# A change to a kernel

A Trainium2 kernel in raw Bass. Each change is traced through the code before it is run; then its result is given, and at the end why.

## The inputs

From the reference program:

~~~python
D_MODEL = 2048
BATCH = 1
SEQ = 256
DEPTH = 1
DEC_BATCH = 8
DEC_SEQ = 4
PAST_LEN = 2048
PAGE_SIZE = 128
SSM_EXPAND = 2
D_INNER = SSM_EXPAND * D_MODEL
HEAD_DIM = 64
SSM_HEADS = D_INNER // HEAD_DIM
N_GROUPS = 8
HEADS_PER_GROUP = SSM_HEADS // N_GROUPS
D_STATE = 128
CONV_WIDTH = 4
CONV_DIM = D_INNER + 2 * N_GROUPS * D_STATE
CHUNK = 128
S5_WIDTH = D_MODEL
S5_GROUP = 16
S5_GROUPS = S5_WIDTH // S5_GROUP
S5_STATE = 64
D_FF = ((8 * D_MODEL // 3 + 255) // 256) * 256
EPS = 1e-6
OFF_XBC = D_INNER
OFF_DT = OFF_XBC + CONV_DIM
OFF_U = OFF_DT + SSM_HEADS
OFF_GA = OFF_U + S5_WIDTH
OFF_GB = OFF_GA + D_MODEL
IN_DIM = OFF_GB + D_MODEL
kernel_name = 'hybrid_ssd_s5_gated_decoder_step'
~~~

The reference program's inputs, by name, type and shape:

~~~text
x_prompt: float32 [1, 256, 2048]
x_sample: float32 [8, 4, 2048]
state_ssm: float32 [1, 8, 64, 64, 128]
state_conv: float32 [1, 8, 3, 6144]
state_s5_re: float32 [1, 8, 128, 64]
state_s5_im: float32 [1, 8, 128, 64]
norm_mix_pre: float32 [1, 2048]
norm_mix_post: float32 [1, 2048]
norm_ffn_pre: float32 [1, 2048]
norm_ffn_post: float32 [1, 2048]
w_in: float32 [1, 2048, 16448]
conv_w: float32 [1, 4, 6144]
conv_b: float32 [1, 6144]
dt_bias: float32 [1, 64]
a_log: float32 [1, 64]
d_ssm: float32 [1, 64]
norm_ssm: float32 [1, 4096]
w_ssm_out: float32 [1, 4096, 2048]
s5_lambda_re: float32 [1, 128, 64]
s5_lambda_im: float32 [1, 128, 64]
s5_log_dt: float32 [1, 128]
s5_b_re: float32 [1, 128, 64, 16]
s5_b_im: float32 [1, 128, 64, 16]
s5_c_re: float32 [1, 128, 16, 64]
s5_c_im: float32 [1, 128, 16, 64]
s5_d: float32 [1, 2048]
w_glu: float32 [1, 2048, 4096]
w_out: float32 [1, 2048, 2048]
w_ffn_up: float32 [1, 2048, 11264]
w_ffn_down: float32 [1, 5632, 2048]
~~~

## The kernel

This version passes the check below. Parts that the changes do not touch are left out, as marked.

~~~python
from contextlib import ExitStack
import numpy as np
import concourse.bass as bass
from concourse import mybir
F32 = mybir.dt.float32
F32R = mybir.dt.float32r
ALU = mybir.AluOpType
ACT = mybir.ActivationFunctionType
ds = bass.ds
P = 128
D_MODEL = 2048
SEQ = 256
DB = 8
DL = 4
T = SEQ + DB * DL
TOK = [(0, 128), (128, 128), (256, 32)]
# ... lines 17 to 19 left out
NG = 8
HG = HEADS // NG
NS = 128
# ... lines 23 to 27 left out
D_FF = 5632
EPS = 1e-6
OFF_XBC = D_INNER
OFF_B = OFF_XBC + D_INNER
# ... lines 32 to 35 left out
KT = D_MODEL // P
# ... lines 37 to 39 left out
FT = D_FF // P
XR = 3 + SEQ + DB * (3 + DL)
XO = XR - 3
PAIRS = S5G // 2
NK = T // DL
PB = 8
# ... lines 46 to 55 left out
C_TAIL = C_IT1 + 28 * 7
C_GATE = C_TAIL + 20
C_GLU = C_GATE + 64
C_OUT = C_GLU + 64
C_UP = C_OUT + 32
# ... lines 61 to 80 left out
SHARED = {
# ... lines 82 to 86 left out
    'tbd_zero': ('dec_raw', 1), 'bbar_ready': ('a_exp', 1), 'u2_landed': ('x_landed', 48),
    'skip_landed': ('params_landed', 192), 's5_states_turned': ('x_rms', 2), 's5_states_ready': ('x_rstd', 2),
# ... lines 89 to 105 stand in the diff
NAMES = ['x_prompt', 'x_sample', 'state_ssm', 'state_conv', 'state_s5_re', 'state_s5_im',
         'norm_mix_pre', 'norm_mix_post', 'norm_ffn_pre', 'norm_ffn_post', 'w_in', 'conv_w', 'conv_b',
# ... lines 108 to 110 left out
OUTS = [('y_prompt', (1, SEQ, D_MODEL)), ('y_sample', (DB, DL, D_MODEL)),
# ... lines 112 to 123 left out
def build(nc, a, o):
    w_in = a['w_in'][0]
    w_ssm_out = a['w_ssm_out'][0]
    w_glu = a['w_glu'][0]
# ... lines 128 to 135 stand in the diff
    u_dram = nc.dram_tensor("u_scratch", (D_MODEL, DL * NK), F32, kind="Internal").ap()
    y5_dram = nc.dram_tensor("y5_scratch", (D_MODEL, DL * NK), F32, kind="Internal").ap()
    base = 16512
    top = nc.sbuf_usable_end
    used = {}
    def sb(name, shape, dt, at):
        n = 4
        for s in shape[1:]:
            n *= s
        end = (at + n + 31) // 32 * 32
        assert end <= top, (name, end, top)
        used[name] = (at, end)
        return nc.alloc_sbuf_tensor_at(name, list(shape), dt, offset=at), end
    at = base
    ident, at = sb("ident", [P, P], F32, at)
    ones, at = sb("ones", [P, P], F32, at)
    tri, at = sb("tri", [P, P], F32, at)
    btri, at = sb("btri", [32, 32], F32, at)
    bones, at = sb("bones", [32, 32], F32, at)
    bmask, at = sb("bmask", [96, DB], F32, at)
    eps1, at = sb("eps1", [P, 4], F32, at)
    sel, at = sb("sel", [P, 32], F32, at)
# ... lines 158 to 164 stand in the diff
    gcv, at = sb("gcv", [P, 5, 6], F32, at)
    gnv, at = sb("gnv", [P, 2, 4], F32, at)
    rstd, at = sb("rstd", [P, T], F32, at)
    sst, at = sb("sst", [P, T], F32, at)
    raw, at = sb("raw", [P, RING, 1024], F32, at)
    ring_raw_at = used["raw"][0]
    w_hi, at = sb("w_hi", [P, RING, 1024], F32R, at)
    w_lo, at = sb("w_lo", [P, RING, 1024], F32R, at)
    h_at = at
    h_hi, at = sb("h_hi", [P, KT, T], F32R, at)
    h_lo, at = sb("h_lo", [P, KT, T], F32R, at)
    free_at = at
    N_PRE, N_POST, N_FPRE, N_FPOST, V_CB, V_CW, V_NS, V_D5 = 0, 16, 32, 48, 64, 112, 304, 336
    ya, at = sb("ya", [P, KT, T], F32, at)
    ya_end = at
    y_hi, at = sb("y_hi", [P, 4, T], F32R, at)
    y_lo, at = sb("y_lo", [P, 4, T], F32R, at)
    craw, at = sb("craw", [P, 2, XR + 1], F32, at)
    cacc, at = sb("cacc", [P, 2, XO], F32, at)
    hist, at = sb("hist", [P, 6, 24], F32, at)
    cnew, at = sb("cnew", [P, 6, 27], F32, at)
    xc, at = sb("xc", [P, 2, 6, T], F32, at)
    zs, at = sb("zs", [P, 2, 4, T], F32, at)
    ssd_at = at
    xdt, at = sb("xdt", [P, 3, 512], F32, at)
    xw, at = sb("xw", [P, 4, 512], F32, at)
    btok, at = sb("btok", [P, 3, NS], F32, at)
    bm, at = sb("bm", [96, DB, NS], F32R, at)
    xws, _ = sb("xws", [96, 512], F32R, used["xw"][0] + 2 * 2048)
    bst, _ = sb("bst", [96, NS], F32R, used["btok"][0] + 2 * 4 * NS)
    cbm, at = sb("cbm", [P, T], F32, at)
    abc, at = sb("abc", [P, HG, T], F32, at)
    ee, at = sb("ee", [P, 4, 160], F32, at)
    ht, at = sb("ht", [P, 512], F32, at)
    offe, at = sb("offe", [P, 512], F32, at)
    yb, at = sb("yb", [P, 4, T], F32, at)
    h0, at = sb("h0", [P, 4, 4, NS], F32, at)
    h0t, at = sb("h0t", [P, 2, 512], F32, at)
    cst, _ = sb("cst", [24, 768], F32, used["h0t"][0])
    cout, at = sb("cout", [27, 768], F32, at)
    pout, at = sb("pout", [P, 512], F32, at)
    cth = craw[:, :, 3:3 + XO]
    th = craw[:, :, 3:3 + T]
    at = ssd_at
    xnat, at = sb("xnat", [P, 3, D_MODEL], F32, at)
    xts, at = sb("xts", [P, 3, T], F32, at)
    hf, at = sb("hf", [P, 3, T], F32, at)
    vraw, at = sb("vraw", [P, 4, P], F32, at)
    rowv, at = sb("rowv", [P, 3, HEADS], F32, at)
    dw, at = sb("dw", [P, 7, 3 * HEADS], F32, at)
    sx, at = sb("sx", [P, 4], F32, at)
    dtT, at = sb("dtT", [HEADS, T], F32, at)
    acsT, at = sb("acsT", [HEADS, T], F32, at)
    eacT, at = sb("eacT", [HEADS, T - P], F32, at)
    x_sq, _ = sb("x_sq", [P, D_MODEL], F32, h_at)
    at = used["ya"][0]
    qbd, at = sb("qbd", [P, 2, PB, P], F32, at)
    qbd2, at = sb("qbd2", [P, 2, PB, P], F32, at)
    pw5, at = sb("pw5", [P, 2, PB, P], F32, at)
    tm5, at = sb("tm5", [P, 2, 512], F32, at)
    en5, at = sb("en5", [P, 9, 2, PAIRS], F32, at)
    assert at <= used["xc"][0]
    x_at = used["xc"][0]
    u2, _ = sb("u2", [P, PAIRS, NK], F32, x_at)
    bbt, _ = sb("bbt", [P, 3, PAIRS, S5C], F32, x_at)
    uo, _ = sb("uo", [P, 2, T], F32, used["u2"][1] - 2 * T * 4)
    assert used["uo"][0] >= used["zs"][0] and used["uo"][1] <= used["zs"][0] + 4 * T * 4
    gs5, at = sb("gs5", [P, PAIRS, S5C], F32, used["u2"][1])
    sh5, at = sb("sh5", [P, 3, P], F32, at)
    bb5, at = sb("bb5", [P, 2, PAIRS, S5C], F32, at)
    assert used["bb5"][0] >= used["xdt"][0] and at <= used["xws"][0]
    ct5, at = sb("ct5", [P, 2, PAIRS, S5C], F32, at)
    pq5, at = sb("pq5", [P, 2, DL, PAIRS], F32, at)
    gth, at = sb("gth", [P, 2, T], F32, at)
    st5, at = sb("st5", [P, 72, 2, PAIRS], F32, top // 32 * 32 - 72 * 2 * PAIRS * 4)
    assert used["st5"][0] >= used["gth"][1] and used["gth"][1] >= used["abc"][0]
    cn5, at = sb("cn5", [P, 2, 8, P], F32, used["gth"][1])
    assert at <= used["abc"][1]
    sn5, at = sb("sn5", [PAIRS, 2, DB, P], F32, used["st5"][1] - 2 * DB * P * 4)
    assert used["sn5"][0] >= used["h0t"][0]
    pr5, at = sb("pr5", [P, 14, PAIRS], F32, used["craw"][0])
    ln5, at = sb("ln5", [PAIRS, 3, P], F32, at)
    ldt, at = sb("ldt", [PAIRS, 2], F32, at)
    assert used["ln5"][0] >= used["cacc"][0] and at <= used["cnew"][0]
    scr5, _ = sb("scr5", [P, 2, 2 * PAIRS], F32, used["cm"][0])
    rt5, _ = sb("rt5", [P, 2, P], F32, used["cm"][0])
    po5, at = sb("po5", [P, 2, DL, PAIRS], F32, used["tokv"][0])
    a4x, at = sb("a4x", [P, 2, PAIRS], F32, at)
    lam, at = sb("lam", [P, 3, PAIRS], F32, at)
    assert at <= used["tokv"][1]
    dd5, _ = sb("dd5", [P, PAIRS, S5C], F32, used["bb5"][0])
    tbd, _ = sb("tbd", [P, 2, PB, P], F32, used["pw5"][0])
    fin5, at = sb("fin5", [P, 2, 9, PAIRS], F32, used["ct5"][0])
    tmf, at = sb("tmf", [P, 9, PAIRS], F32, at)
    assert at <= used["ct5"][1]
    fo5, at = sb("fo5", [PAIRS, 18, P], F32, used["tbd"][0])
    assert at <= used["en5"][0]
    yt5, _ = sb("yt5", [P, KT, T], F32, used["u2"][0])
    gsq, at = sb("gsq", [P, 2, T], F32, used["bb5"][0])
    gar, at = sb("gar", [P, 2, T], F32, at)
    assert at <= used["bb5"][1]
    v_hi, at = sb("v_hi", [P, KT, T], F32R, used["st5"][0])
    v_lo, at = sb("v_lo", [P, KT, T], F32R, at)
    mixb, at = sb("mixb", [P, 4, 3, T], F32, used["ya"][0])
# ... lines 269 to 286 stand in the diff
        s0, s1, s2, s3 = side
        sems = {}
        def sem(name):
            name, _ = SHARED.get(name, (name, 0))
            if name not in sems:
                sems[name] = ctx.enter_context(nc.semaphore(name))
            return sems[name]
# ... lines 294 to 300 stand in the diff
        freed = sem("acc_freed")
        def reach(name, v):
            return sem(name), v + SHARED.get(name, (name, 0))[1]
        def wait(eng, name, v):
            if not isinstance(v, int) or v > 0:
                eng.wait_ge(*reach(name, v))
# ... lines 307 to 321 left out
        def _(sp):
            for c, (t0, n) in enumerate(TOK[:2]):
                sp.dma_start(xnat[:, c, :], a['x_prompt'][0, t0:t0 + n, :]).then_inc(sem("x_landed"), 16)
            sp.dma_start(xnat[0:32, 2, :], a['x_sample'].rearrange("b t d -> (b t) d")).then_inc(sem("x_landed"), 16)
            def load(c, q, slot, src, n=1024, two=False):
                if not isinstance(c, int) or c >= RING:
                    sp.wait_ge(lo_ready, c - (RING - 1))
                dst = raw[:, slot, 0:n]
                if two:
                    dst = dst.rearrange("p (t s n) -> p t s n", t=n // 256, s=2)
                    halves = [(dst[:, :, k, :], src[:, :, k, :]) for k in range(2)]
                else:
                    dst = dst.rearrange("p (t n) -> p t n", n=src.shape[-1])
                    halves = [(dst[:, 0:2], src[:, 0:2]), (dst[:, 2:], src[:, 2:])]
                for to, of in halves:
                    sp.dma_start(to, of).then_inc(landed[slot], 16)
            def rows(w, kc):
                return w[kc * 512:(kc + 1) * 512, :].rearrange("(t p) n -> p t n", p=P)
            def rows2(w, kc):
                return w[kc * 512:(kc + 1) * 512, :].rearrange("(t p) (s n) -> p t s n", p=P, s=2)
# ... lines 342 to 357 left out
                sp.wait_ge(sem("conv_rows_ready"), n + 1)
# ... lines 359 to 538 left out
            with sp.Fori(1, 4) as i:
                for b in range(4):
                    glu_chunks(i * 4 + b)
                    if b == 0:
                        sp.wait_ge(*reach("merged", i * 4 - 4))
                        mix_load(i * 4 - 1, 3)
                    else:
                        sp.wait_ge(*reach("merged", i * 4 + (b - 4)))
# ... lines 547 to 583 stand in the diff
            for m, v in ((ident, 0.0), (ones, 1.0), (tri, 1.0), (btri, 1.0), (bones, 1.0), (bmask, 1.0), (sh5, None)):
# ... lines 585 to 587 left out
            pool.affine_select(out=ident[:, :], in_=ident[:, :], compare_op=ALU.not_equal, fill=1.0,
# ... lines 589 to 636 left out
        def _(act):
            copy = lambda out, in_, **k: nc.scalar.activation(out, in_, ACT.Copy, **k)
# ... lines 639 to 646 left out
            for k, nm in enumerate(('dt_bias', 'a_log', 'd_ssm')):
                act.dma_start(rowv[:, k, :], a[nm].to_broadcast([P, HEADS])).then_inc(pl, 16)
            act.wait_ge(sem("x_landed"), 48)
            for c, (t0, n) in enumerate(TOK):
                wait(act, "x_squared", c)
                nc.scalar.activation(x_sq[0:n, :], xnat[0:n, c, :], ACT.Square, accum_out=sx[0:n, c:c + 1]).then_inc(sem("x_squared"), 1)
            act.wait_ge(sem("x_squared"), 3)
            act.wait_ge(sem("masks_made"), 26)
            nc.scalar.activation(sx[:, 0:2], sx[:, 0:2], ACT.Sqrt, scale=1.0 / D_MODEL, bias=eps1[:, 0:1]).then_inc(sem("x_rms"), 1)
            nc.scalar.activation(sx[0:32, 2:3], sx[0:32, 2:3], ACT.Sqrt, scale=1.0 / D_MODEL, bias=eps1[0:32, 0:1]).then_inc(sem("x_rms"), 1)
            act.wait_ge(sem("x_rstd_spread"), 1)
            copy(rstd[:, :], s3[:, 0:T]).then_inc(sem("rstd_copied"), 1)
# ... lines 659 to 669 stand in the diff
            act.wait_ge(sem("h_scaled"), KT)
            copy(h_hi[:, KT - 1, :], hf[:, (KT - 1) % 3, :]).then_inc(sem("h_rounded"), 1)
            def split(c, q, slot, n=1024):
                act.wait_ge(landed[slot], q * 32 + 32)
                if not isinstance(c, int) or c >= RING:
                    act.wait_ge(multiplied, c - (RING - 1))
                copy(w_hi[:, slot, 0:n], raw[:, slot, 0:n]).then_inc(hi_ready, 1)
            def split_at(g, t):
                split(chunk_at(g, t) + LEAD, quarter(g, t + LEAD), (t + LEAD) % 4)
            def conv_in(k, n, c_last, par):
                act.wait_ge(multiplied, c_last + 1)
# ... lines 681 to 685 left out
                src = acc_of(par, 8 + k // 2)[k % 2]
# ... lines 687 to 691 left out
                act.wait_ge(sem("conv_vectors"), n + 1)
                nc.scalar.activation(cacc[:, b, :], craw[:, b, 0:XO], ACT.Identity, bias=gcv[:, 0, k:k + 1],
                                     scale=gcv[:, 1, k:k + 1]).then_inc(sem("conv_tap0"), 1)
# ... lines 695 to 715 left out
                        act.wait_ge(sem("b_turned"), g + 1)
# ... lines 717 to 719 left out
                        copy(bst[32:64, :], s0[0:32, 256:384]).then_inc(sem("btok_ready"), 1)
                    if t == 5:
                        act.wait_ge(sem("xw_ready"), g * 4 + 4)
# ... lines 723 to 725 left out
                        act.wait_ge(sem("ht_ready"), g + 1)
# ... lines 727 to 739 left out
                        act.wait_ge(sem("y_gated"), g + 1)
# ... lines 741 to 743 left out
                            copy(y_hi[:, i, :], yb[:, i, :], scale=gnv[:, 0, i:i + 1]).then_inc(sem("y_rounded"), 1)
# ... lines 745 to 749 left out
                        act.wait_ge(sem("history_turned"), n + 1)
# ... lines 751 to 766 left out
                        copy(cout[:, 512:768], s3[0:27, 0:256]).then_inc(sem("conv_rows_ready"), 1)
# ... lines 768 to 782 left out
            act.wait_ge(sem("acs_turned"), 1)
            copy(acsT[:, :], s1[0:HEADS, 0:T]).then_inc(sem("acs_copied"), 1)
            nc.scalar.activation(eacT[:, :], s1[0:HEADS, P:T], ACT.Exp).then_inc(sem("acs_copied"), 1)
            act.wait_ge(sem("acs_copied"), 2)
# ... lines 787 to 817 left out
            def norm(k, scale, eps, summed=None):
                act.wait_ge(*reach(*(summed or ("squares_summed", min(k, 3)))))
                act.activation(rstd[:, :], s0[:, 0:T], ACT.Sqrt, scale=scale, bias=eps1[:, eps:eps + 1]).then_inc(sem("rms_ready"), 1)
            def splits(k, c0, t):
                act_c = k * 4 + (c0 + t + LEAD)
                split(act_c, k + (c0 + t + LEAD) // 4, (t + LEAD) % 4)
# ... lines 824 to 830 left out
                    act.wait_ge(sem("heads_ready"), NG)
# ... lines 832 to 917 left out
                    copy(v_hi[:, feature_tile(i), :], yt5[:, i, :]).then_inc(sem("v_rounded"), 1)
# ... lines 919 to 968 left out
            def glu(k, b):
# ... lines 970 to 973 left out
                nc.scalar.activation(gl[:, b, 0, :], acc[2 * ((129 + b) % 2) + 1][:, 0:T], ACT.Tanh, scale=0.25).then_inc(sem("glu_tanh"), 1)
                act.wait_ge(*reach("glu_summed", k + 1))
                copy(mg_hi[:, ds(k, 1), :].rearrange("p o t -> p (o t)"), gl[:, b, 1, :]).then_inc(sem("glu_rounded"), 1)
# ... lines 977 to 979 left out
            with act.Fori(1, 8) as i:
                glu(i * 2, 0)
                glu(i * 2 + 1, 1)
            def squared(k, b, c_last, s_sq, s_sum, sq, base_og):
                for m in range(2):
# ... lines 985 to 1017 stand in the diff
                up(i * 2, 0)
                up(i * 2 + 1, 1)
            def down(k, b, last=False):
                for t in range(12):
                    tt = t + LEAD
                    if last and tt >= 12:
# ... lines 1024 to 1029 stand in the diff
            with act.Fori(1, 3) as i:
                down(i * 2, 0)
# ... lines 1032 to 1042 stand in the diff
            def split(c, slot, n=1024):
                dve.wait_ge(hi_ready, c + 1)
                tt(w_lo[:, slot, 0:n], raw[:, slot, 0:n], w_hi[:, slot, 0:n].bitcast(F32), ALU.subtract).then_inc(lo_ready, 1)
# ... lines 1046 to 1065 left out
                    dve.wait_ge(sem("xT_copied"), i + 1)
                    wait(dve, "h_ready", i - 2)
                    stt(hf[:, i % 3, :], xts[:, i % 3, :], vec[:, N_PRE + i:N_PRE + i + 1], rstd[:, :],
                        ALU.mult, ALU.mult).then_inc(sem("h_scaled"), 1)
# ... lines 1070 to 1285 left out
            dve.tensor_copy(tokv[:, ACS:ACS + 2, :], s2[:, 0:128].rearrange("p (c h) -> p c h", c=2))
            link(dve.tensor_copy(tokv[0:32, ACS + 2, :], s2[0:32, 128:192]))
            tt(tokv[:, DEC:DEC + 2, :], s3[:, 0:128].rearrange("p (c h) -> p c h", c=2), tokv[:, ACS:ACS + 2, :], ALU.subtract)
            tt(tokv[0:32, DEC + 2, :], s3[0:32, 128:192], tokv[0:32, ACS + 2, :], ALU.subtract)
            dve.tensor_copy(tokv[:, CDEC, :], s3[:, 64:128]).then_inc(sem("dec_raw"), 1)
            for t in range(8, 28):
# ... lines 1292 to 1299 stand in the diff
                side_work(t, 0, 0, True, True)
# ... lines 1301 to 1314 left out
            t0, t1, t2 = [bbt[:, k] for k in range(3)]
# ... lines 1316 to 1387 left out
            def norm(k):
                dve.wait_ge(sem("rms_ready"), k)
                dve.reciprocal(rstd[:, :], rstd[:, :]).then_inc(sem("rstd_ready"), 1)
                dve.wait_ge(sem("rstd_ready"), k)
            def splits(k, c0, t):
                split(k * 4 + (c0 + t + LEAD), (t + LEAD) % 4)
            def tile(v, i):
                return v[:, ds(i, 1), :].rearrange("p o t -> p (o t)")
# ... lines 1396 to 1545 left out
            def glu(k, b, q):
# ... lines 1547 to 1555 left out
                dve.wait_ge(freed, k + 1)
                gb = mixb[:, b, 2, :].rearrange("p (k j) -> p k j", j=DL)
                stt(gb, gb, 1.0, v.rearrange("p (j k) -> p k j", j=DL), ALU.add, ALU.mult).then_inc(sem("glu_gated"), 1)
                dve.wait_ge(*reach("glu_gated", k + 1))
                dve.wait_ge(*reach("mix_normed", k + 1))
                stt(v, mixb[:, b, 2, :], 0.25, skip, ALU.mult, ALU.add).then_inc(sem("glu_summed"), 1)
                dve.wait_ge(*reach("glu_summed", k + 1))
                dve.wait_ge(*reach("glu_rounded", k + 1))
                tt(tile(mg_lo, k), v, tile(mg_hi, k).bitcast(F32), ALU.subtract).then_inc(sem("merged"), 1)
            with dve.Fori(0, 4) as i:
# ... lines 1566 to 1625 stand in the diff
                for t in range(12):
                    tt_ = t + LEAD
# ... lines 1628 to 1634 stand in the diff
            down(1, 1)
            with dve.Fori(1, 3) as i:
                down(i * 2, 0)
# ... lines 1638 to 1651 stand in the diff
            one = dict(start=True, stop=True)
            def turn(out, in_):
                k = in_.shape[0]
                return pe.transpose(out, in_, ident[0:k, 0:k])
            def chunk(c, slot, pair, xh, xl, tiles, first, last, width=2 * P, split=None, between=None):
                pe.wait_ge(lo_ready, c + 1)
                n = len(tiles)
                for i, kt in enumerate(tiles):
                    if split is not None:
                        pe.wait_ge(sem("y_split"), split + i)
                    for m in range(width // P):
                        o_ = acc[2 * pair + m][:, 0:T]
                        at_ = i * width + m * P
                        wh, wl = w_hi[:, slot, at_:at_ + P], w_lo[:, slot, at_:at_ + P]
                        mm(o_, wh, xh[:, kt, :], start=first and i == 0, stop=False)
                        mm(o_, wh, xl[:, kt, :], start=False, stop=False)
                        done = mm(o_, wl, xh[:, kt, :], start=False, stop=last and i == n - 1)
                    if between:
                        between(i)
                done.then_inc(multiplied, 1)
# ... lines 1672 to 1869 left out
            def sum_squares():
                mm(s0[:, 0:T], ones[:, :], sst[:, :], **one).then_inc(sem("squares_summed"), 1)
# ... lines 1872 to 1910 left out
            def outgroup(k, c0, pair, xh, xl, ready=None):
                for kc in range(4):
                    if ready:
                        pe.wait_ge(*reach(ready, 4 * kc + 4))
                    chunk(k * 4 + (c0 + kc), kc, pair, xh, xl, range(4 * kc, 4 * kc + 4), kc == 0, kc == 3)
# ... lines 1916 to 2017 left out
            for z in range(SLOTS):
# ... lines 2019 to 2028 left out
                if z < GATE0:
                    k = 5 + (z - U_LATE) // 4
                    pair = (15 + k) % 2
# ... lines 2032 to 2035 left out
                else:
                    k = (z - GATE0) // 4
                    pair = (113 + k) % 2
# ... lines 2039 to 2043 left out
            pe.wait_ge(*reach("v_ready", 16))
            def glu(k, b, ready=None):
# ... lines 2046 to 2048 left out
                outgroup(k, C_GLU, (129 + b) % 2, v_hi, v_lo, ready)
            glu(0, 0)
            glu(1, 1)
# ... lines 2052 to 2076 stand in the diff
                up(i * 2 + 1, 1)
            def down(k, b, ready=None):
                pe.wait_ge(freed, k + (24 + FT - 1))
                for i in range(12):
                    tiles = range(4 * i, 4 * i + 4) if i < 8 else range(32 + 3 * (i - 8), 35 + 3 * (i - 8))
# ... lines 2082 to 2105 stand in the diff
    from concourse.bass_utils import run_bass_kernel_spmd as _run
    nc = _bacc.Bacc("TRN2", target_bir_lowering=False, num_devices=1)
# ... lines 2108 to 2117 left out
~~~

## The check

Each version is built for the chip and then run in the instruction-level simulator with its race detector on. The run must end, and the outputs must be finite and agree with the reference within bounds. A version can fail by a data race, a semaphore race, a deadlock, NaN or inf, wrong values, a read of memory that it has not written, or a refusal by the build. The simulator fills memory that was never written with NaN and refuses most reads of bytes that still belong to an earlier tile.

## Change 1, to the kernel above

~~~diff
--- before.py
+++ after.py
@@ -89,17 +89,22 @@
     's5_finals_turned': ('x_squared', 3), 'fo_copied': ('dt_act', 3), 'glu_tanh': ('z_tanh', 32),
     'glu_gated': ('z_done', 32), 'gate_tanh': ('conv_tanh', 48), 'mix_gated': ('conv_out', 48),
     'f_tanh': ('conv_tap0', 48), 'f_silu': ('seg_clamped', 24), 'f_out': ('seg_exp', 24),
-    'f_rounded': ('m_ready', 24), 'f_split': ('xdt_ready', 24), 'glu_summed': ('b_turned', 8),
+    'f_rounded': ('m_ready', 24), 'f_split': ('y_gated', 8), 'glu_summed': ('b_turned', 8),
     'glu_rounded': ('cb_ready', 8), 'merged': ('x01_turned', 8), 'm_squared': ('x2_turned', 8),
-    'm_normed': ('y0_ready', 8), 'x1_ready': ('y1_ready', 8), 'v_rounded': ('h_rounded', 16),
-    'v_ready': ('h_ready', 16), 'h2_scaled': ('h_scaled', 16), 'h2_rounded': ('h_rounded', 32),
-    'h2_ready': ('h_ready', 32), 'x1_landed': ('xT_landed', 16), 'gelu_arg': ('ht_ready', 8),
+    'x1_ready': ('y1_ready', 8), 'v_rounded': ('h_rounded', 16),
+    'v_ready': ('h_ready', 16), 'h2_rounded': ('h_rounded', 32),
+    'h2_ready': ('h_ready', 32), 'gelu_arg': ('ht_ready', 8),
     'gelu_tanh': ('ht_copied', 8), 'gelu_out': ('off1_ready', 8),
     'ya_stored': ('prompt_state_stored', 128), 'gate_stored': ('conv_stored', 768), 'mix_normed': ('off1_scaled', 8),
     'mix_landed0': ('h0_landed0', 256), 'mix_landed1': ('h0_landed1', 256), 'mix_landed2': ('h0_landed2', 256),
     'mix_landed3': ('h0_landed3', 256),
     'skip_masked': ('cm_ready', 8), 'skip_added': ('read_copied', 8), 'finals_done': ('off2_ready', 8),
     't_shifted': ('bst_ready', 8), 'c_landed': ('acs_landed', 512), 'b_landed': ('decay_landed', 256),
+    'mt_ready': ('x_turned', 16), 'm_turned': ('xT_copied', 16), 'mT_copied': ('xw_ready', 32),
+    'sums_ready': ('x_rstd_spread', 1), 'rms_tokens': ('acs_turned', 1), 'rstd_tokens': ('acs_copied', 2),
+    'x1_turned': ('history_turned', 8), 'x1_squares': ('conv_vectors', 8), 'rstd2_sum': ('group_vectors', 8),
+    'rstd2_spread': ('heads_ready', 8 + 16), 'rstd2_ready': ('xdt_ready', 24), 'f_scaled': ('conv_rows_ready', 8),
+    'fw_ready': ('y_rounded', 32), 'f_turned': ('cb_masked', 8), 'fT_copied': ('btok_ready', 8),
     'r_product': ('conv_tapped', 144), 'r_copied': ('conv_in_ready', 48), 't_product': ('conv_rows', 48),
     't_copied': ('heads_ready', 8), 'ya_front': ('history_ready', 8), 'o_products': ('xws_rounded', 8), 'o_matrices': ('xws_ready', 8),
 }
@@ -128,8 +133,7 @@
     w_out = a['w_out'][0]
     w_up = a['w_ffn_up'][0]
     w_down = a['w_ffn_down'][0]
-    xT_dram = nc.dram_tensor("xT_scratch", (P, KT * T), F32, kind="Internal").ap()
-    x1_dram = nc.dram_tensor("x1_scratch", (P, KT * T), F32, kind="Internal").ap()
+    x1_dram = nc.dram_tensor("x1_scratch", (T, D_MODEL), F32, kind="Internal").ap()
     acs_dram = nc.dram_tensor("acs_scratch", (HEADS, T), F32, kind="Internal").ap()
     eac_dram = nc.dram_tensor("eac_scratch", (HEADS, T - P), F32, kind="Internal").ap()
     mix_dram = nc.dram_tensor("mix_scratch", (P, 3, KT, T), F32, kind="Internal").ap()
@@ -158,7 +162,7 @@
     cm, at = sb("cm", [P, DB, 32], F32, at)
     vec, at = sb("vec", [P, 64 + 48 + 192 + 48], F32, at)
     dcol, at = sb("dcol", [P, HEADS // 2], F32, at)
-    sx2, at = sb("sx2", [P, 2], F32, at)
+    sx2, at = sb("sx2", [P, 8], F32, at)
     tokv, at = sb("tokv", [P, 13, HEADS], F32, at)
     DT, DTA, ACS, DEC, CDEC = 0, 3, 6, 9, 12
     gtv, at = sb("gtv", [P, 13, HG], F32, at)
@@ -269,18 +273,25 @@
     gl, at = sb("gl", [P, 2, 2, T], F32, at)
     mg_hi, at = sb("mg_hi", [P, KT, T], F32R, used["v_hi"][0] - 2 * KT * T * 4)
     mg_lo, at = sb("mg_lo", [P, KT, T], F32R, at)
-    mt, at = sb("mt", [P, KT, T], F32, ya_end)
+    mT, at = sb("mT", [P, 3, D_MODEL], F32, used["ya"][0])
+    mt, at = sb("mt", [P, 2, 2, T], F32, at)
     msq, at = sb("msq", [P, 3, T], F32, at)
     assert at <= used["mg_hi"][0]
-    x1, _ = sb("x1", [P, KT, T], F32, used["ya"][0])
+    x1T, at = sb("x1T", [P, 3, D_MODEL], F32, used["v_hi"][0])
+    ss2, at = sb("ss2", [P, 3, 4], F32, at)
+    fg, at = sb("fg", [P, 2, 3, T], F32, at)
     f_hi, at = sb("f_hi", [P, FT, T], F32R, free_at)
     f_lo, at = sb("f_lo", [P, FT, T], F32R, at)
-    fg, at = sb("fg", [P, 2, 2, T], F32, at)
-    fsq, at = sb("fsq", [P, 2, T], F32, at)
-    fT, at = sb("fT", [P, KT, T], F32, h_at)
-    x1r, at = sb("x1r", [P, KT, T], F32, at)
+    assert at <= used["ss2"][0]
+    fT, at = sb("fT", [P, 3, D_MODEL], F32, h_at)
+    xr0, at = sb("xr0", [P, D_MODEL], F32, at)
+    xr2b, at = sb("xr2b", [32, D_MODEL // 2], F32, at)
     assert at <= free_at
-    on, at = sb("on", [P, 3, D_MODEL], F32, free_at)
+    xr1, at = sb("xr1", [P, D_MODEL], F32, used["f_lo"][1])
+    xr2a, at = sb("xr2a", [32, D_MODEL // 2], F32, at)
+    fw, at = sb("fw", [P, 2, T], F32, at)
+    fsq, at = sb("fsq", [P, 2, T], F32, used["tokv"][0])
+    assert at <= used["tokv"][1]
     with ExitStack() as ctx:
         acc = [ctx.enter_context(nc.psum_tensor(f"acc{i}", [P, 512], F32)) for i in range(4)]
         side = [ctx.enter_context(nc.psum_tensor(f"side{i}", [P, 512], F32)) for i in range(4)]
@@ -294,7 +305,6 @@
         landed = [sem(f"chunk_landed{i}") for i in range(RING)]
         h0_landed = [sem(f"h0_landed{i}") for i in range(4)]
         h0_stored = [sem(f"h0_stored{i}") for i in range(4)]
-        xT_stored = [sem(f"xT_stored{i}") for i in range(3)]
         hi_ready = sem("w_hi_ready")
         lo_ready = sem("w_lo_ready")
         multiplied = sem("chunk_multiplied")
@@ -547,37 +557,51 @@
                         mix_load(i * 4 + (b - 1), b - 1)
             sp.wait_ge(*reach("merged", 12))
             mix_load(15, 3)
-            with sp.Fori(0, 8) as k:
+            def out_chunks(k):
                 for kc in range(4):
                     load(k * 4 + (C_OUT + kc), 0, kc, rows(w_out, kc)[:, :, ds(k * 256, 256)])
-            sp.wait_ge(*reach("merged", 16))
-            for k, s in enumerate(xT_stored):
-                sp.wait_ge(s, 16 * len(range(k, KT, 3)))
-            sp.dma_start(x1[:, :, :], xT_dram.rearrange("p (i t) -> p i t", i=KT)).then_inc(sem("xT_landed"), 16)
-            for c in range(4):
-                load(C_UP + c, 0, c, rows2(w_up, c)[:, :, :, 0:P], two=True)
-            sp.wait_ge(sem("x1_squared"), 16)
-            sp.dma_start(x1_dram.rearrange("p (i t) -> p i t", i=KT), x1[:, :, :]).then_inc(sem("x1_stored"), 16)
-            with sp.Fori(1, FT) as k:
+            for k in range(3):
+                out_chunks(k)
+            sp.wait_ge(multiplied, C_OUT)
+            for c, (t0, n) in enumerate(TOK[:2]):
+                sp.dma_start(x1T[:, c, :], a['x_prompt'][0, t0:t0 + n, :]).then_inc(sem("xT_landed"), 16)
+            sp.dma_start(x1T[0:32, 2, :], a['x_sample'].rearrange("b t d -> (b t) d")).then_inc(sem("xT_landed"), 16)
+            with sp.Fori(3, 8) as k:
+                out_chunks(k)
+            def up_chunks(k):
                 for kc in range(4):
                     load(k * 4 + (C_UP + kc), 0, kc, rows2(w_up, kc)[:, :, :, ds(k * P, P)], two=True)
+            up_chunks(0)
+            up_chunks(1)
+            sp.wait_ge(*reach("x1_ready", 12))
+            for c, (t0, n) in enumerate(TOK):
+                sp.dma_start(x1_dram[t0:t0 + n, :], x1T[0:n, c, :]).then_inc(sem("x1_stored"), 16)
+            with sp.Fori(2, FT) as k:
+                up_chunks(k)
             def down(k, i):
                 r0, n = (i * 4, 4) if i < 8 else (32 + (i - 8) * 3, 3)
                 src = w_down[r0 * P:(r0 + n) * P, :].rearrange("(t p) n -> p t n", p=P)[:, :, ds(k * 256, 256)]
                 load(k * 12 + (C_DOWN + i), 0, i % 4, src, n=n * 256)
             for i in range(12):
                 down(0, i)
-            sp.wait_ge(sem("x1_stored"), 16)
+            sp.wait_ge(sem("x1_stored"), 48)
             sp.wait_ge(multiplied, C_DOWN)
-            sp.dma_start(x1r[:, :, :], x1_dram.rearrange("p (i t) -> p i t", i=KT)).then_inc(sem("x1_landed"), 16)
+            sp.wait_ge(*reach("f_split", FT))
+            sp.dma_start(xr0[:, :], x1_dram[0:P, :]).then_inc(sem("x1_landed"), 16)
+            sp.dma_start(xr1[:, :], x1_dram[P:2 * P, :]).then_inc(sem("x1_landed"), 16)
+            sp.dma_start(xr2a[:, :], x1_dram[2 * P:T, 0:D_MODEL // 2]).then_inc(sem("x1_landed"), 16)
+            sp.dma_start(xr2b[:, :], x1_dram[2 * P:T, D_MODEL // 2:]).then_inc(sem("x1_landed"), 16)
             with sp.Fori(1, 8) as k:
                 for i in range(12):
                     down(k, i)
-            sp.wait_ge(sem("out_rows"), 12)
-            for c, (t0, n) in enumerate(TOK[:2]):
-                sp.dma_start(o['y_prompt'][0, t0:t0 + n, :], on[:, c, :]).then_inc(sem("y_stored"), 16)
-            sp.dma_start(o['y_sample'].rearrange("b t d -> (b t) d"), on[0:32, 2, :]).then_inc(sem("y_stored"), 16)
-            sp.wait_ge(sem("y_stored"), 48)
+            y_s = o['y_sample'].rearrange("b t d -> (b t) d")
+            for j in range(4):
+                cols = slice(j * 512, (j + 1) * 512)
+                for c, (t0, n) in enumerate(TOK):
+                    sp.wait_ge(sem("y_ready"), 3 * j + c + 1)
+                    dst = o['y_prompt'][0, t0:t0 + n, cols] if c < 2 else y_s[:, cols]
+                    sp.dma_start(dst, fT[0:n, c, cols]).then_inc(sem("y_stored"), 16)
+            sp.wait_ge(sem("y_stored"), 16 * 12)
         @block.gpsimd
         def _(pool):
             made = sem("masks_made")
@@ -659,11 +683,8 @@
             for i in range(KT):
                 act.wait_ge(sem("x_turned"), i + 1)
                 if i >= 3:
-                    act.wait_ge(xT_stored[i % 3], 16 * (i // 3))
                     act.wait_ge(sem("h_scaled"), i - 2)
                 copy(xts[:, i % 3, :], acc[i % 4][:, 0:T]).then_inc(sem("xT_copied"), 1)
-                act.wait_ge(sem("xT_copied"), i + 1)
-                act.dma_start(xT_dram[:, i * T:(i + 1) * T], xts[:, i % 3, :]).then_inc(xT_stored[i % 3], 16)
                 if i:
                     act.wait_ge(sem("h_scaled"), i)
                     copy(h_hi[:, i - 1, :], hf[:, (i - 1) % 3, :]).then_inc(sem("h_rounded"), 1)
@@ -985,33 +1006,53 @@
                     act.wait_ge(multiplied, c_last + 1)
                     wait(act, s_sum, k * 2 + (m - 1))
                     nc.scalar.activation(sq[:, m, :], acc[2 * ((base_og + b) % 2) + m][:, 0:T], ACT.Square).then_inc(sem(s_sq), 1)
+            def rows_copy(k, b, s_turned, s_copied, dst):
+                act.wait_ge(*reach(s_turned, k + 1))
+                cols = ds(k * 256, 256)
+                copy(dst[:, 0:2, cols], side[2 * b][:, :].rearrange("p (c n) -> p c n", c=2))
+                copy(dst[0:32, 2, cols], side[2 * b + 1][0:32, 0:256]).then_inc(sem(s_copied), 1)
+            def rms_tokens(n):
+                act.wait_ge(*reach("sums_ready", n))
+                act.activation(sx2[:, 2:4], s1[:, 256:258], ACT.Sqrt, scale=1.0 / D_MODEL, bias=eps1[:, 1:2])
+                act.activation(sx2[0:32, 4:5], s1[0:32, 258:259], ACT.Sqrt, scale=1.0 / D_MODEL,
+                               bias=eps1[0:32, 1:2]).then_inc(sem("rms_tokens"), 1)
             def proj(k, b):
                 for t in range(4):
                     splits(k, C_OUT, t)
+                    if t == 3 and not (isinstance(k, int) and k == 0):
+                        rows_copy(k - 1, 1 - b, "m_turned", "mT_copied", mT)
                 squared(k, b, k * 4 + (C_OUT + 3), "m_squared", "m_summed", msq, 145)
             proj(0, 0)
             proj(1, 1)
             with act.Fori(1, 4) as i:
                 proj(i * 2, 0)
                 proj(i * 2 + 1, 1)
-            norm(2, 1.0 / D_MODEL, 1)
-            for i in range(KT):
-                act.wait_ge(*reach("x1_ready", i + 1))
-                wait(act, "x1_summed", i - 1)
-                nc.scalar.activation(msq[:, i % 2, :], x1[:, i, :], ACT.Square).then_inc(sem("x1_squared"), 1)
-            norm(3, 1.0 / D_MODEL, 0, summed=("x1_summed", KT))
-            for i in range(KT):
-                act.wait_ge(*reach("h2_scaled", i + 1))
-                copy(h_hi[:, i, :], msq[:, i % 3, :]).then_inc(sem("h2_rounded"), 1)
+            rms_tokens(1)
+            rows_copy(7, 1, "m_turned", "mT_copied", mT)
+            splits(0, C_UP, 0)
+            for j in range(4):
+                for i in range(4 * j, 4 * j + 4):
+                    act.wait_ge(*reach("x1_turned", i + 1))
+                    copy(h_hi[:, i, :], side[i % 4][:, 0:T], scale=vec[:, N_FPRE + i:N_FPRE + i + 1]).then_inc(sem("h2_rounded"), 1)
+                for c, (t0, n) in enumerate(TOK):
+                    wait(act, "x1_squares", 3 * j + c)
+                    nc.scalar.activation(msq[0:n, 0:2, :].rearrange("p k t -> p (k t)")[:, 0:512], x1T[0:n, c, j * 512:(j + 1) * 512],
+                                         ACT.Square, accum_out=ss2[0:n, c, j:j + 1]).then_inc(sem("x1_squares"), 1)
+            act.wait_ge(*reach("rstd2_sum", 2))
+            act.activation(sx2[:, 5:8], ss2[:, :, 0:1].rearrange("p c o -> p (c o)"), ACT.Sqrt, scale=1.0 / D_MODEL,
+                           bias=eps1[:, 0:1]).then_inc(sem("rms_tokens"), 1)
             def up(k, b, last=False):
-                for t in range(4):
+                first = isinstance(k, int) and k == 0
+                for t in range(1 if first else 0, 4):
+                    if first and t == 3:
+                        act.wait_ge(*reach("rstd2_spread", 1))
+                        copy(rstd[:, :], s3[:, 0:T]).then_inc(sem("rstd2_ready"), 1)
                     splits(k, C_UP, t)
-                act.wait_ge(multiplied, k * 4 + (C_UP + 4))
+                act.wait_ge(*reach("f_scaled", k + 1))
                 wait(act, "f_split", k - 1)
-                nc.scalar.activation(fg[:, b, 0, :], acc[2 * ((153 + b) % 2)][:, 0:T], ACT.Tanh, scale=0.5).then_inc(sem("f_tanh"), 1)
+                nc.scalar.activation(fg[:, b, 0, :], fg[:, b, 1, :], ACT.Tanh, scale=0.5).then_inc(sem("f_tanh"), 1)
                 act.wait_ge(*reach("f_out", k + 1))
-                copy(f_hi[:, ds(k, 1), :].rearrange("p o t -> p (o t)"), fg[:, b, 1, :]).then_inc(sem("f_rounded"), 1)
-            act.wait_ge(sem("x1_stored"), 16)
+                copy(f_hi[:, ds(k, 1), :].rearrange("p o t -> p (o t)"), fg[:, b, 2, :]).then_inc(sem("f_rounded"), 1)
             up(0, 0)
             up(1, 1)
             with act.Fori(1, FT // 2) as i:
@@ -1024,6 +1065,8 @@
                         continue
                     n = 1024 if tt % 12 < 8 else 768
                     split(k * 12 + (C_DOWN + tt), k * 3 + (C_DOWN + tt) // 4, tt % 4, n)
+                    if t == 5 and not (isinstance(k, int) and k == 0):
+                        rows_copy(k - 1, 1 - b, "f_turned", "fT_copied", fT)
                 squared(k, b, k * 12 + (C_DOWN + 11), "f_squared", "f_summed", fsq, 197)
             down(0, 0)
             down(1, 1)
@@ -1032,11 +1075,8 @@
                 down(i * 2 + 1, 1)
             down(6, 0)
             down(7, 1, last=True)
-            norm(4, 1.0 / D_MODEL, 1)
-            for c, (t0, n) in enumerate(TOK):
-                for j in range(4):
-                    act.wait_ge(sem("out_turned"), 4 * c + j + 1)
-                    copy(on[0:n, c, j * 512:(j + 1) * 512], side[j][0:n, :]).then_inc(sem("out_rows"), 1)
+            rms_tokens(2)
+            rows_copy(7, 1, "f_turned", "fT_copied", fT)
         @block.vector
         def _(dve):
             tt, stt, ts = dve.tensor_tensor, dve.scalar_tensor_tensor, dve.tensor_scalar
@@ -1292,8 +1332,6 @@
                 split_at(-1, t)
                 side_work(t, -1, 1, False, True)
             dve.wait_ge(sem("dec_ready"), 1)
-            for k, s in enumerate(xT_stored):
-                dve.wait_ge(s, 16 * len(range(k, KT, 3)))
             for t in range(28):
                 if t >= 8:
                     split_at(0, t)
@@ -1566,60 +1604,86 @@
                 for b in range(4):
                     glu(i * 4 + b, b, i)
             dve.memset(sst[:, :], 0.0).then_inc(sem("sst_zero"), 1)
-            def summed(k, b, s_sq, s_sum, sq, dst, base_og):
+            def summed(k, b, s_sq, s_sum, sq, dst, s_dst, w, base_og):
                 for m in range(2):
                     dve.wait_ge(*reach(s_sq, k * 2 + (m + 1)))
-                    dve.tensor_copy(tile(dst, k * 2 + m), acc[2 * ((base_og + b) % 2) + m][:, 0:T]).then_inc(sem(s_sum + "_copied"), 1)
+                    ts(dst[:, m, :], acc[2 * ((base_og + b) % 2) + m][:, 0:T], vec[:, ds(k * 2 + (w + m), 1)], None,
+                       ALU.mult).then_inc(sem(s_dst), 1)
                     wait(dve, s_sum, k * 2 + m)
                     tt(sst[:, :], sst[:, :], sq[:, m, :], ALU.add).then_inc(sem(s_sum), 1)
-                dve.wait_ge(sem(s_sum + "_copied"), k * 2 + 2)
+                dve.wait_ge(*reach(s_dst, k * 2 + 2))
                 dve.wait_ge(*reach(s_sum, k * 2 + 2))
                 dve.tensor_copy(sx2[:, 0:1], eps1[:, 0:1]).then_inc(freed, 1)
+            def rstd_tokens(n):
+                dve.wait_ge(*reach("rms_tokens", n))
+                v, m = (sx2[:, 2:4], sx2[0:32, 4:5])
+                dve.reciprocal(v, v).then_inc(sem("rstd_tokens"), 1)
+                dve.reciprocal(m, m).then_inc(sem("rstd_tokens"), 1)
             def proj(k, b):
                 for t in range(4):
                     splits(k, C_OUT, t)
-                summed(k, b, "m_squared", "m_summed", msq, mt, 145)
-            dve.wait_ge(sem("sst_zero"), 1)
+                wait(dve, "m_turned", k - 1)
+                summed(k, b, "m_squared", "m_summed", msq, mt[:, b], "mt_ready", N_POST, 145)
+            dve.memset(ss2[:, :, :], 0.0).then_inc(sem("sst_zero"), 1)
+            dve.wait_ge(sem("sst_zero"), 2)
             proj(0, 0)
             proj(1, 1)
             with dve.Fori(1, 4) as i:
                 proj(i * 2, 0)
                 proj(i * 2 + 1, 1)
-            norm(2)
-            dve.memset(sst[:, :], 0.0).then_inc(sem("sst_zero"), 1)
-            dve.wait_ge(sem("xT_landed"), 16)
-            dve.wait_ge(sem("sst_zero"), 2)
-            for i in range(KT + 1):
-                if i < KT:
-                    stt(mt[:, i, :], mt[:, i, :], vec[:, N_POST + i:N_POST + i + 1], rstd[:, :], ALU.mult, ALU.mult).then_inc(sem("m_normed"), 1)
-                if 1 <= i <= KT:
-                    dve.wait_ge(*reach("m_normed", i))
-                    tt(x1[:, i - 1, :], x1[:, i - 1, :], mt[:, i - 1, :], ALU.add).then_inc(sem("x1_ready"), 1)
-            norm(3)
-            for i in range(KT + 1):
-                if i < KT:
-                    wait(dve, "h2_ready", i - 2)
-                    stt(msq[:, i % 3, :], x1[:, i, :], vec[:, N_FPRE + i:N_FPRE + i + 1], rstd[:, :],
-                        ALU.mult, ALU.mult).then_inc(sem("h2_scaled"), 1)
-                if i >= 1:
-                    dve.wait_ge(*reach("h2_scaled", i))
-                    dve.wait_ge(*reach("h2_rounded", i))
-                    tt(h_lo[:, i - 1, :], msq[:, (i - 1) % 3, :], h_hi[:, i - 1, :].bitcast(F32), ALU.subtract).then_inc(sem("h2_ready"), 1)
+            splits(0, C_UP, 0)
+            rstd_tokens(1)
+            dve.wait_ge(*reach("rstd_tokens", 2))
+            dve.wait_ge(sem("xT_landed"), 48)
+            def x1_block(j):
+                wait(dve, "mT_copied", 2 * j + 2)
+                for c, (t0, n) in enumerate(TOK):
+                    v = x1T[0:n, c, j * 512:(j + 1) * 512]
+                    stt(v, mT[0:n, c, j * 512:(j + 1) * 512], sx2[0:n, 2 + c:3 + c], v, ALU.mult, ALU.add).then_inc(sem("x1_ready"), 1)
+            def h2_remainder(j):
+                for i in range(4 * j, 4 * j + 4):
+                    dve.wait_ge(*reach("h2_rounded", i + 1))
+                    stt(h_lo[:, i, :], side[i % 4][:, 0:T], vec[:, N_FPRE + i:N_FPRE + i + 1], h_hi[:, i, :].bitcast(F32),
+                        ALU.mult, ALU.subtract).then_inc(sem("h2_ready"), 1)
+            x1_block(0)
+            x1_block(1)
+            h2_remainder(0)
+            x1_block(2)
+            h2_remainder(1)
+            x1_block(3)
+            h2_remainder(2)
+            h2_remainder(3)
+            dve.wait_ge(*reach("x1_squares", 12))
+            tt(ss2[:, :, 0:2], ss2[:, :, 0:2], ss2[:, :, 2:4], ALU.add).then_inc(sem("rstd2_sum"), 1)
+            dve.wait_ge(*reach("rstd2_sum", 1))
+            tt(ss2[:, :, 0:1], ss2[:, :, 0:1], ss2[:, :, 1:2], ALU.add).then_inc(sem("rstd2_sum"), 1)
+            dve.wait_ge(*reach("rms_tokens", 2))
+            dve.reciprocal(sx2[:, 5:8], sx2[:, 5:8]).then_inc(sem("rstd_tokens"), 1)
             def up(k, b):
-                for t in range(4):
+                for t in range(1 if isinstance(k, int) and k == 0 else 0, 4):
                     splits(k, C_UP, t)
                 pair = (153 + b) % 2
-                v = fg[:, b, 1, :]
+                a_, b_, v = fg[:, b, 1, :], fg[:, b, 2, :], fg[:, b, 2, :]
+                if isinstance(k, int) and k == 0:
+                    dve.wait_ge(*reach("rstd2_ready", 1))
+                dve.wait_ge(multiplied, k * 4 + (C_UP + 4))
+                wait(dve, "f_split", k - 1)
+                tt(a_, acc[2 * pair][:, 0:T], rstd[:, :], ALU.mult).then_inc(sem("f_scaled"), 1)
+                tt(b_, acc[2 * pair + 1][:, 0:T], rstd[:, :], ALU.mult).then_inc(freed, 1)
                 dve.wait_ge(*reach("f_tanh", k + 1))
-                stt(v, fg[:, b, 0, :], 1.0, acc[2 * pair][:, 0:T], ALU.add, ALU.mult).then_inc(sem("f_silu"), 1)
+                stt(a_, fg[:, b, 0, :], 1.0, a_, ALU.add, ALU.mult).then_inc(sem("f_silu"), 1)
                 dve.wait_ge(*reach("f_silu", k + 1))
-                tt(v, v, acc[2 * pair + 1][:, 0:T], ALU.mult).then_inc(sem("f_out"), 1)
+                tt(v, a_, b_, ALU.mult).then_inc(sem("f_out"), 1)
                 dve.wait_ge(*reach("f_out", k + 1))
-                dve.tensor_copy(sx2[:, 1:2], eps1[:, 0:1]).then_inc(freed, 1)
                 dve.wait_ge(*reach("f_rounded", k + 1))
                 tt(tile(f_lo, k), v, tile(f_hi, k).bitcast(F32), ALU.subtract).then_inc(sem("f_split"), 1)
-            dve.wait_ge(sem("x1_stored"), 16)
-            with dve.Fori(0, FT // 2) as i:
+            up(0, 0)
+            up(1, 1)
+            with dve.Fori(1, 10) as i:
+                up(i * 2, 0)
+                up(i * 2 + 1, 1)
+            dve.wait_ge(sem("x1_stored"), 48)
+            with dve.Fori(10, FT // 2) as i:
                 up(i * 2, 0)
                 up(i * 2 + 1, 1)
             def down(k, b, last=False):
@@ -1628,7 +1692,8 @@
                     if last and tt_ >= 12:
                         continue
                     split(k * 12 + (C_DOWN + tt_), tt_ % 4, 1024 if tt_ % 12 < 8 else 768)
-                summed(k, b, "f_squared", "f_summed", fsq, fT, 197)
+                wait(dve, "f_turned", k)
+                summed(k, b, "f_squared", "f_summed", fsq, fw, "fw_ready", N_FPOST, 197)
             dve.memset(sst[:, :], 0.0).then_inc(sem("sst_zero"), 1)
             dve.wait_ge(sem("sst_zero"), 3)
             down(0, 0)
@@ -1638,14 +1703,16 @@
                 down(i * 2 + 1, 1)
             down(6, 0)
             down(7, 1, last=True)
-            norm(4)
-            dve.wait_ge(*reach("x1_landed", 16))
-            for i in range(KT + 1):
-                if i < KT:
-                    stt(fT[:, i, :], fT[:, i, :], vec[:, N_FPOST + i:N_FPOST + i + 1], rstd[:, :], ALU.mult, ALU.mult).then_inc(sem("f_normed"), 1)
-                if i >= 1:
-                    dve.wait_ge(sem("f_normed"), i)
-                    tt(x1r[:, i - 1, :], x1r[:, i - 1, :], fT[:, i - 1, :], ALU.add).then_inc(sem("y_ready"), 1)
+            rstd_tokens(2)
+            dve.wait_ge(*reach("rstd_tokens", 5))
+            dve.wait_ge(sem("x1_landed"), 64)
+            for j in range(4):
+                dve.wait_ge(*reach("fT_copied", 2 * j + 2))
+                cols = slice(j * 512, (j + 1) * 512)
+                for c, (t0, n) in enumerate(TOK):
+                    x = (xr0[:, cols], xr1[:, cols], (xr2a, xr2b)[j // 2][:, (j % 2) * 512:(j % 2 + 1) * 512])[c]
+                    v = fT[0:n, c, cols]
+                    stt(v, v, sx2[0:n, 2 + c:3 + c], x, ALU.mult, ALU.add).then_inc(sem("y_ready"), 1)
         @block.tensor
         def _(pe):
             mm = pe.matmul
@@ -2052,25 +2119,62 @@
             with pe.Fori(1, 8) as i:
                 glu(i * 2, 0)
                 glu(i * 2 + 1, 1)
-            def proj(k, b, ready=None):
+            def rows_turn(src, b):
+                for m in range(2):
+                    for c, (t0, n) in enumerate(TOK):
+                        bank = side[2 * b][0:n, c * 256 + m * P:c * 256 + (m + 1) * P] if c < 2 else side[2 * b + 1][0:n, m * P:(m + 1) * P]
+                        last = turn(bank, src[:, m, t0:t0 + n])
+                return last
+            def m_turn(k, b):
+                pe.wait_ge(*reach("mt_ready", k * 2 + 2))
+                wait(pe, "mT_copied", k - 1)
+                rows_turn(mt[:, b], b).then_inc(sem("m_turned"), 1)
+            def f_turn(k, b):
+                pe.wait_ge(*reach("fw_ready", k * 2 + 2))
+                wait(pe, "fT_copied", k - 1)
+                rows_turn(fw, b).then_inc(sem("f_turned"), 1)
+            def token_sums():
+                for c, (t0, n) in enumerate(TOK):
+                    last = mm(s1[0:n, 256 + c:257 + c], sst[:, t0:t0 + n], ones[:, 0:1], **one)
+                last.then_inc(sem("sums_ready"), 1)
+            def proj(k, b):
                 pe.wait_ge(freed, k + 15)
-                outgroup(k, C_OUT, (145 + b) % 2, mg_hi, mg_lo, ready)
-            proj(0, 0, "merged")
+                for kc in range(4):
+                    if isinstance(k, int) and k == 0:
+                        pe.wait_ge(*reach("merged", 4 * kc + 4))
+                    chunk(k * 4 + (C_OUT + kc), kc, (145 + b) % 2, mg_hi, mg_lo, range(4 * kc, 4 * kc + 4), kc == 0, kc == 3)
+                    if kc == 1 and not (isinstance(k, int) and k == 0):
+                        m_turn(k - 1, 1 - b)
+            proj(0, 0)
             proj(1, 1)
             with pe.Fori(1, 4) as i:
                 proj(i * 2, 0)
                 proj(i * 2 + 1, 1)
+            pe.wait_ge(*reach("mT_copied", 7))
             pe.wait_ge(*reach("m_summed", 16))
-            sum_squares()
-            pe.wait_ge(sem("rms_ready"), 2)
+            token_sums()
+            m_turn(7, 1)
             for i in range(KT):
-                pe.wait_ge(sem("x1_squared"), i + 1)
-                last = mm(s0[:, 0:T], ones[:, :], msq[:, i % 2, :], start=i == 0, stop=i == KT - 1)
-                last.then_inc(sem("x1_summed"), 1)
-            def up(k, b, ready=None):
+                pe.wait_ge(*reach("x1_ready", 3 * (i // 4 + 1)))
+                if i == 0:
+                    pe.wait_ge(*reach("rms_tokens", 1))
+                if i == 2:
+                    pe.wait_ge(*reach("mT_copied", 8))
+                wait(pe, "h2_ready", i - 3)
+                for c, (t0, n) in enumerate(TOK):
+                    last = turn(side[i % 4][:, t0:t0 + n], x1T[0:n, c, i * P:(i + 1) * P])
+                last.then_inc(sem("x1_turned"), 1)
+            def up(k, b):
                 pe.wait_ge(freed, k + 23)
-                outgroup(k, C_UP, (153 + b) % 2, h_hi, h_lo, ready)
-            up(0, 0, "h2_ready")
+                outgroup(k, C_UP, (153 + b) % 2, h_hi, h_lo, "h2_ready" if isinstance(k, int) and k == 0 else None)
+            def rstd_spread():
+                pe.wait_ge(*reach("rstd_tokens", 3))
+                pe.wait_ge(*reach("h2_ready", 16))
+                for c, (t0, n) in enumerate(TOK):
+                    last = mm(s3[:, t0:t0 + n], sx2[0:n, 5 + c:6 + c].to_broadcast([n, P]), ident[0:n, 0:n], **one)
+                last.then_inc(sem("rstd2_spread"), 1)
+            up(0, 0)
+            rstd_spread()
             up(1, 1)
             with pe.Fori(1, FT // 2) as i:
                 up(i * 2, 0)
@@ -2082,24 +2186,17 @@
                     if ready:
                         pe.wait_ge(*reach(ready, tiles[-1] + 1))
                     chunk(k * 12 + (C_DOWN + i), i % 4, (197 + b) % 2, f_hi, f_lo, tiles, i == 0, i == 11)
+                    if i == 3 and not (isinstance(k, int) and k == 0):
+                        f_turn(k - 1, 1 - b)
             down(0, 0, "f_split")
             down(1, 1)
             with pe.Fori(1, 4) as i:
                 down(i * 2, 0)
                 down(i * 2 + 1, 1)
+            pe.wait_ge(*reach("fT_copied", 7))
             pe.wait_ge(*reach("f_summed", 16))
-            pe.wait_ge(sem("rms_ready"), 3)
-            sum_squares()
-            pe.wait_ge(sem("rstd_ready"), 4)
-            for c, (t0, n) in enumerate(TOK):
-                for j in range(4):
-                    if c:
-                        pe.wait_ge(sem("out_rows"), 4 * (c - 1) + j + 1)
-                    else:
-                        pe.wait_ge(sem("y_ready"), 4 * j + 4)
-                    for i in range(4):
-                        last = turn(side[j][0:n, i * P:(i + 1) * P], x1r[:, 4 * j + i, t0:t0 + n])
-                    last.then_inc(sem("out_turned"), 1)
+            token_sums()
+            f_turn(7, 1)
 def kernel(**inputs):
     import numpy as _np
     import concourse.bacc as _bacc
~~~

### Trace

1. The diff in order.
   - `SHARED`: new aliases with bases, among them `rms_tokens` on `acs_turned` (base 1), `rstd_tokens` on `acs_copied` (2) and `sums_ready` on `x_rstd_spread` (1). `f_split` moves to `y_gated`.
   - DRAM: `xT_dram` is removed and `x1_dram` becomes (T, D_MODEL).
   - SBUF: `sx2` grows to 8 columns. New are `mT`, two-slot `mt`, `x1T`, `ss2`, three-plane `fg`, row-major `fT`, `xr0`, `xr1`, `xr2a`, `xr2b`, `fw`, and `fsq` in `tokv`.
   - SP: `x1T` loads, `x1_dram` stores, `xr*` reloads, and 12 output stores.
   - ACT: `rows_copy`, `rms_tokens`, squares with `accum_out`, and tanh from `fg`.
   - DVE: scaling in `summed`, `rstd_tokens`, `x1_block`, `h2_remainder`, and a new `up` and tail.
   - PE: `rows_turn`, `token_sums`, `x1T` turns, and `rstd_spread`.

2. Does the layout overlap live data? With RING at 4, `h_at` comes to 76448 and `free_at` to 113312. `fT` (24576), `xr0` (8192) and `xr2b` (4096) end at exactly 113312. `f_hi` and `f_lo` take 50688 each and end at 214688. `xr1` ends at 222880, `xr2a` at 226976 and `fw` at 229280. The Trainium skill gives 224 KiB active, which is 229376. The value of `nc.sbuf_usable_end` is not printed, so a margin of 96 bytes is the best that can be formed.

3. `f_lo` shares its tail with `x1T`, since the assert only bounds it by `ss2`. Could it overwrite x1 before the store? With that assert `x1T` starts at 190112 or higher, so the first touching tile is k = 22 at the earliest. DVE does `dve.wait_ge(sem("x1_stored"), 48)` before i = 10, which is k = 20. Three stores of 16 make 48, so this is closed.

4. `xr1` and `xr2a` lie over `fg`, `ss2` and the tail of `x1T`. SP waits for `x1_stored` 48, `multiplied` C_DOWN and `f_split` FT before those loads. The last `fg` read of each k is the `f_split` subtraction or precedes it, so the bytes are dead.

5. `x1T` and `ss2` lie over `v_hi` and `v_lo`. The loads wait for `multiplied >= C_OUT`, meaning every GLU chunk is done. The `ss2` memset on DVE follows the last `glu`, whose gating uses accumulators from finished chunks. This also closes.

6. Projection loop. Proj 0 makes `mt_ready` 1 and 2. PE turns it after kc == 1 of proj 1 into side[0] and side[1]. ACT copies it in proj 1 at t == 3. DVE reuses slot b at k only after `m_turned` k-1, which covers k-2. Middle k = 4: PE needs `mT_copied` 3 before turning k = 3, ACT's copy of k = 2 having come one trip earlier. Last: `token_sums` writes s1 columns 256 to 258 after `mT_copied` 7, the last b = 0 copy, while `m_turn(7, 1)` uses side[2] and side[3]. ACT's read of s1 therefore meets no PE write to that bank.

7. x1 turns. i = 0 waits `rms_tokens` 1, so s1 is free by i = 1. i = 2 waits `mT_copied` 8. From i = 4, `h2_ready` i-3 means both readers of side[i%4] are finished. DVE reads bank i%4 after ACT's `h2_rounded` i+1, while ACT moves to another bank. Each ACT square follows an `x1_turned` that implies the block's three `x1_ready`. DVE runs blocks 0 and 1, remainder 0, then block 2, and nothing it waits for needs a later DVE step.

8. Squares and the second norm. `ss2` is zeroed, so rows 32 to 127 of c = 2 give sqrt(eps), not NaN. The two folds are each waited through `rstd2_sum`. The middle activation writes `sx2[:, 5:8]` and increments `rms_tokens`; DVE waits `reach("rms_tokens", 2)` and takes the reciprocal. The count then is 1 from `rms_tokens(1)` plus 1 here, which is 2. The wait is right at this place.

9. Does `rstd_spread` block the first up group? ACT waits for it at t == 3, before splitting chunk 3 + LEAD. Chunks 0 to 3 were split by then for LEAD of 1 or more, so PE can finish `up(0, 0)` and spread.

10. `up` itself: DVE scales both accumulators by `rstd`, and `freed` sits on the second, so PE may reuse the pair. ACT's tanh waits `f_scaled` k+1 and DVE overwrites `a_` only after `f_tanh`. The `b_` plane is reused after `f_split` k-1.

11. Down loop: single-slot `fw` is rewritten after `f_turned` k. PE turns k-1 at i == 3 and ACT copies at t == 5. The producer of `fw_ready` for k-1 needs only down k-1, so no cycle appears.

12. Tail. ACT ends with `rms_tokens(2)`: it waits `sums_ready` 2, writes `sx2[:, 2:4]` and `sx2[0:32, 4:5]`, then increments `rms_tokens`. DVE ends with `rstd_tokens(2)`, which does `dve.wait_ge(*reach("rms_tokens", n))` with n = 2. Which increment meets that? The increments are: first call to 1, the activation on `sx2[:, 5:8]` to 2, the final call to 3. The final result is therefore count 3, yet DVE waits for 2, raw value 3 on `acs_turned`. That was reached before the first up group was scaled.

13. Could another wait order the two? `rstd_tokens` is counted 2 + 1 + 2 = 5 and `wait_ge(... 5)` does include the middle increment, but it is met only by DVE's own reciprocals. ACT's sqrt depends on PE's `token_sums`, which waits `f_summed` 16 from DVE's last `summed`. DVE goes from there straight to the reciprocal. `x1_landed` and `fT_copied` come after it, and `fT_copied` 2 is long met. So the reciprocals read and write `sx2[:, 2:4]` and `sx2[0:32, 4:5]` while ACT writes the same bytes, with no edge either way. The Trainium skill says engines run in parallel and synchronize only through semaphores.

14. Consequence in values: DVE would invert the old reciprocals of the mixer norm, and `y_ready` rows for j = 0 could use them. The race detector should object to the accesses themselves before any comparison of outputs.

15. Weighing. Layout and the earlier handovers close, with the unseen `sbuf_usable_end` and the strided `"p c o -> p (c o)"` view as small build risks. The missing ordering on `sx2` is present on every schedule. The forecast is a data race between ACT's final sqrt and DVE's final reciprocal.

Verdict before the run: it fails with a data race (chance of passing: 4 in 100).

### Result

The version failed with a data race.

~~~text
RaceCondition: Single-core race (core 0)
WRITE(sx2_60) without proper synchronization with prior op READ(sx2_60) which is DVE instruction #3155, but this WRITE is only synchronized with DVE instructions through #3145.
Prior Instruction I-10221 : DVE TensorScalarPtr wait:S[btok_ready]>=14 out=[dt.float32@fT_156_set+1024:[[6144, 128], [1, 512]]] in=[dt.float32@fT_156_set+1024:[[6144, 128], [1, 512]], dt.float32@sx2_60_set+2:[[8, 128], [1, 1]], dt.float32@xr0_157_set+1024:[[2048, 128], [1, 512]]] op0=AluOpType.mult reverse0=False op1=AluOpType.add reverse1=False apply_transpose=False is_tensor_scalar_addr=False is_scalar_tensor_tensor=True is_tensor_tensor_scan=False negate_second_output=False  update:S[y_ready]++1
Current Instruction I-6055 : ACT Activation wait:S[x_rstd_spread]>=3 out=[dt.float32@sx2_60_set+2:[[8, 128], [1, 2]]] in=[dt.float32@side1_set+256:[[512, 128], [1, 2]], dt.float32@eps1_55_set+1:[[4, 128], [1, 1]], 0.00048828125, 0] func=ActivationFunctionType.Sqrt 
~~~

## Trying a fix

Steps 12 and 13 found this. The WRITE is ACT's final Sqrt on `sx2[:, 2:4]` (`x_rstd_spread` >= 3 is `sums_ready` 2); the READ is DVE's tail `stt` at j = 2. DVE's last call must wait for `rms_tokens` 3, and its argument serves only that wait.

~~~diff
--- before.py
+++ after.py
@@ -1704,5 +1704,5 @@
             down(6, 0)
             down(7, 1, last=True)
-            rstd_tokens(2)
+            rstd_tokens(3)
             dve.wait_ge(*reach("rstd_tokens", 5))
             dve.wait_ge(sem("x1_landed"), 64)
~~~

Raw `acs_turned` 4 is reached only by ACT's final sqrt, so both reciprocals and every tail read follow it. ACT needs `sums_ready` 2, which PE posts after `f_summed` 16 and `fT_copied` 7; neither depends on the tail, so no cycle forms. The total of 5 on `rstd_tokens` is unchanged. The race stopped the run near its end, so the remaining risk is a fault in the last copies, the stores or the output values. Chance of passing: 90 in 100.

The patched version passed the check.

The run confirms that the count of 3 orders ACT's final sqrt before the tail, and that the outputs then agree within the bounds; the patched version was not run on a chip. It does not test the reciprocals' own race apart from the reported read. The patch cures the fault: the added order is the one the data needs, and the change stays whole. The first call's 1 is right, so no other call needs mending.

## Why change 1 failed

Where a semaphore's increments land in a fixed order, as ACT's three on `rms_tokens` do here, a wait for at least a count puts what follows the wait after the increments up to that count, and not after a later increment. The Trainium skill says that engines synchronize through semaphores alone, so the count of 2, reached by the middle activation, gave DVE no edge from ACT's final sqrt. Before the change each norm had its own number: DVE's `norm(4)` waited for `rms_ready` 4, one per ACT `norm` call, including the last. On a chip DVE could scale with the wrong statistic (not run).

The trace in hindsight. The forecast was right, for the real cause. Step 12 decided it by counting the increments. Step 13 names the reciprocals as the racing access; the message names a later `y_ready` read of the same column, and the missing edge is the same. Step 6 is false in "PE needs `mT_copied` 3 before turning k = 3": the inner call is `m_turn(3)`, so `wait(pe, "mT_copied", k - 1)` asks for 2, the copies of k = 0 and 1. That still frees the banks, and the step's conclusion stands. Step 2 took RING as 4 from left-out lines, and step 9 a LEAD of 1 or more. The runs settle the build doubts of steps 2 and 15: the failing version was built and ran as far as the race, and the patched version passed.

To carry over. When a change uses one counted semaphore from several call sites, list every increment in order, with its base, and check that each wait's argument counts the increment it is meant for.
